# A change to a kernel

A Trainium2 kernel in raw Bass. Each change is traced through the code before it is run; then its result is given, and at the end why.

## The inputs

From the reference program:

~~~python
D_MODEL = 1024
BATCH = 1
SEQ = 256
DEPTH = 2
CHUNK = 64
N_MIXERS = 2
MLSTM_HEADS = 4
MLSTM_DK = 128
MLSTM_DV = 256
CONV_W = 4
POOL_WINDOWS = (2, 4, 8, 16)
POOL_GROUPS = 4
POOL_GW = D_MODEL // POOL_GROUPS
MEM_LEN = 256
XATTN_HEADS = 4
XATTN_HD = D_MODEL // XATTN_HEADS
D_FF = 4 * D_MODEL
N_A = (DEPTH + 1) // 2
N_B = DEPTH // 2
ALPHA = (2 * DEPTH) ** 0.25
BETA = (8 * DEPTH) ** -0.25
LN_EPS = 1e-5
DEPTH_2 = 1
N_DIFF_HEADS = 4
DIFF_HEAD_DIM = 64
DIFF_WIDTH = N_DIFF_HEADS * 2 * DIFF_HEAD_DIM
N_MLA_HEADS = 4
MLA_NOPE_DIM = 128
MLA_ROPE_DIM = 64
MLA_QK_DIM = MLA_NOPE_DIM + MLA_ROPE_DIM
MLA_V_DIM = 128
MLA_Q_RANK = 384
MLA_KV_RANK = 256
MLA_WIDTH = N_MLA_HEADS * MLA_V_DIM
MIX_WIDTH = DIFF_WIDTH + MLA_WIDTH
IN_WIDTH = 3 * DIFF_WIDTH + MLA_Q_RANK + MLA_KV_RANK + MLA_ROPE_DIM
IN_SPLITS = [DIFF_WIDTH, 2 * DIFF_WIDTH, 3 * DIFF_WIDTH,
             3 * DIFF_WIDTH + MLA_Q_RANK, 3 * DIFF_WIDTH + MLA_Q_RANK + MLA_KV_RANK]
N_MOD = 6
EPS = 1e-6
def setup_inputs(seed=0):
    out = dict(first_inputs(seed))
    for name, value in second_inputs(seed + 1).items():
        if name != "x":
            out[name + "_2"] = value
    return out
def setup_inputs(seed=0):
    import zlib
    import numpy as np
    out = dict(_drawn_inputs(seed))
    spreads = {}
    factors = {'mlstm_norm_g': 8.0,
     'pool_scale': 8.0,
     'mlp_b1': 6.071,
     'mlp_b2': 3.276,
     'lambda_q1_2': 3.104,
     'g_q_lat_2': 4.933}
    for name, (base, spread) in spreads.items():
        noise = np.random.default_rng([zlib.crc32(name.encode()), seed]).standard_normal(out[name].shape)
        drawn = base * np.exp(spread * noise) if base else spread * noise
        out[name] = __import__('jax').numpy.asarray(drawn.astype(out[name].dtype))
    for name, factor in factors.items():
        out[name] = (out[name] * factor).astype(out[name].dtype)
    return out
~~~

## The kernel

This version passes the check below. Parts that the changes do not touch are left out, as marked.

~~~python
import math
from contextlib import ExitStack
import numpy as np
import concourse.bass as bass
from concourse import mybir
F32 = mybir.dt.float32
F32R = mybir.dt.float32r
ACT = mybir.ActivationFunctionType
ALU = mybir.AluOpType
AX = mybir.AxisListType.X
ALPHA = 4 ** 0.25
LN_EPS = 1e-5
EPS = 1e-6
NEG = -1e30
NR = 4
NS = 4
CH = 2048
# ... lines 18 to 22 left out
class Count:
    known = False
    def __init__(self, sem):
        self.sem, self.at, self.n = sem, {}, 0
    def add(self, key):
        self.n += 1
        assert self.at.setdefault(key, self.n) == self.n, key
        return self.sem
# ... lines 31 to 33 left out
class Steps:
    def __init__(self, sem):
        self.sem, self.n = sem, 0
    def add(self):
        self.n += 1
        return self.sem
# ... lines 40 to 42 left out
    def then_inc(self, sem, by=1):
        return self
    def __getattr__(self, name):
        return lambda *a, **k: self
def chunk_list(I):
# ... lines 48 to 50 left out
    def add(name, src, a, b):
        out.append((name, src, a, b))
# ... lines 53 to 65 left out
    ada = [(k, c) for k in range(8) for c in range(3)]
# ... lines 67 to 117 left out
def build_program(nc, I, out):
    ctx = ExitStack()
    with ctx:
        def sb(name, shape, dt=F32):
            return ctx.enter_context(nc.sbuf_tensor(name, shape, dt))
        def sem(name):
            return ctx.enter_context(nc.semaphore(name))
        counts = []
        def count(name):
            counts.append(Count(sem(name)))
            return counts[-1]
        RAW = [sb(f"raw{i}", [128, CH]) for i in range(NR)]
        WH = [sb(f"wh{i}", [128, CH], F32R) for i in range(NS)]
        WL = [sb(f"wl{i}", [128, CH], F32R) for i in range(NS)]
        X = sb("X", [128, 2, 1024])
        U = sb("U", [128, 2, 1024])
        S = sb("S", [128, 8, 256])
        XH = sb("XH", [128, 8, 256], F32R)
        XL = sb("XL", [128, 8, 256], F32R)
# ... lines 137 to 147 left out
        YB = [ctx.enter_context(nc.psum_tensor(f"YB{i}", [128, 512], F32)) for i in range(4)]
        WB = [ctx.enter_context(nc.psum_tensor(f"WB{i}", [128, 512], F32)) for i in range(4)]
# ... lines 150 to 157 left out
        halves = lambda w: w.rearrange("p (f c) -> p f c", f=2)
# ... lines 159 to 183 left out
        PB = [TMP[:, 1024 + 512 * n:1536 + 512 * n] for n in range(2)]
# ... lines 185 to 197 left out
        PTS = [Uf[:, 1536:1920], AR[:, 5504:5888]]
# ... lines 199 to 213 left out
        LB = BV[1][:, 640:896].rearrange("p (n c) -> p n c", n=4)
        LAM = cols("lam", 4)
        JX = {"mix": [KV[:, 2048:3072], KV[:, 3072:4096]]}
        JX["ffn"] = JX["out"] = [AR[:, 0:1024], AR[:, 1024:2048]]
# ... lines 218 to 224 stand in the diff
        landed = lambda n: (s_raw[n % NR], 16 * (n // NR + 1))
        ends, freed, bank_of, bv_of = {}, {}, {}, {}
        d_idn, d_rows, d_gates, d_tab, d_mem, d_mod, d_wm, d_tb, d_lam, d_out0, d_out1 = (
            sem("in_" + n) for n in "idn rows gates tab mem mod wm tb lam out0 out1".split())
        d_x = [sem(f"in_x{t}") for t in range(2)]
        d_bv = [sem(f"in_bv{n}") for n in range(2)]
        w_hi, w_lo, w_ada, w_pool = (count(n) for n in "w_hi w_lo w_ada w_pool".split())
        pe_turn, pe_front, pe_mlstm, pe_rows, pe_xa, pe_mlp, pe_pool, pe_mod, pe_mix, pe_ffn = (
# ... lines 233 to 240 stand in the diff
        def tensor(e):
            used, holder = [0], [None] * 4
            def bank(key):
                i = used[0] % 4
# ... lines 245 to 250 left out
            def fm(m, a, b, off, o, xh=XH, xl=XL, hi=None, lo=None):
                H, L = WH[m % NS], WL[m % NS]
                at = lambda k: slice(k * b + off, k * b + off + 128)
                e.wait_ge(*w_hi[m])
                for k in range(a):
                    if hi:
                        hi(k)
                    e.matmul(o, H[:, at(k)], xh[:, k, :], start=k == 0, stop=False)
                e.wait_ge(*w_lo[m])
# ... lines 260 to 266 left out
            def tm(m, a, b, c0, c1, o, t, k0, start, stop, xh=XH, xl=XL, hi=None, lo=None, pick=None, amid=None):
                tk = slice(128 * t, 128 * t + 128)
                pick = pick or (lambda w, k: w[:, k * b + c0:k * b + c1])
                H, L = WH[m % NS], WL[m % NS]
                e.wait_ge(*w_hi[m])
                for k in range(a):
                    if hi:
                        hi(k)
                    e.matmul(o, xh[:, k0 + k, tk], pick(H, k), start=start and k == 0, stop=False)
                if amid:
                    amid()
                e.wait_ge(*w_lo[m])
                for k in range(a):
                    e.matmul(o, xh[:, k0 + k, tk], pick(L, k), start=False, stop=False)
                for k in range(a):
                    if lo:
                        lo(k)
                    f = e.matmul(o, xl[:, k0 + k, tk], pick(H, k), start=False, stop=stop and k == a - 1)
                return f
# ... lines 286 to 306 left out
            def pair(s, names, cnt, free):
# ... lines 308 to 316 left out
                def first(n, t):
                    hi = ln_hi(s, t) if n == 0 else None
# ... lines 319 to 360 left out
            for j in range(4):
                m, W = M["in", j], bank(("in", j))
                for f in range(2):
                    p = fm(m, 8, 256, 128 * f, W[:, 256 * f:256 * f + 256],
                           hi=x_hi if j == f == 0 else None, lo=x_lo if j == f == 0 else None)
# ... lines 366 to 415 left out
            def keys(j):
                m, W = M["mk", j], bank(("mk", j))
                for f in range(2):
                    p = fm(m, 8, 256, 128 * f, W[:, 256 * f:256 * f + 256],
                           hi=mt_hi if j == f == 0 else None, lo=mt_lo if j == f == 0 else None)
                p.then_inc(pe_mlstm.add(("mk", j)))
                ends[m] = pe_mlstm["mk", j]
# ... lines 423 to 499 left out
            def xattn(i, s, after):
# ... lines 501 to 518 left out
                def turned(h):
                    W = bank(("xt", i, h))
                    P = halves(PB[h % 2])
# ... lines 522 to 563 left out
            def mlp(i, s, late=None):
                def x(j):
                    return (halves(FH[j % 2]), halves(FL[j % 2]), 0, lambda t, k: e.wait_ge(*act_mlp["h", i, j]),
                            lambda t, k: e.wait_ge(*dve_mlp["h", i, j]))
                def free(t, nb):
                    return act_mlp["ct", i, nb] if t == 0 else dve_ln["u", s, t, nb]
                def up(j):
# ... lines 571 to 574 left out
                    ends[m] = pe_mlp["w1", i, j]
                def down(js):
                    rows(f"w2{i}", js[0], [("w2", i, n) for n in js], [x(n) for n in js], js[0] == 0, js[-1] == 15,
                         free if js[0] == 0 else None)
                pair(s, [("w1", i, 0), ("w1", i, 1)], pe_mlp, lambda n: dve_ln["u", s, 0, n])
# ... lines 580 to 586 left out
                if late:
                    late()
                down([14, 15])
            xattn(0, "00", "01")
            mlp(0, "01")
# ... lines 592 to 598 stand in the diff
                        e.wait_ge(*dve_ln["x", "02", t, k // 4])
                    o = ws[k // 2][:, 256 * (k % 2):256 * (k % 2) + 256]
                    if t == 0:
                        p = e.matmul(o[:, 0:128], X[:, 0, 128 * k:128 * k + 128], wm(k // 2, 0, 128),
                                     start=True, stop=True)
# ... lines 604 to 607 left out
                                     start=False, stop=True)
                    if k % 2:
                        p.then_inc(pe_pool.add((t, k // 2)))
                for g in range(4):
                    if g % 2 == 0:
# ... lines 613 to 624 stand in the diff
                for k in range(16):
                    c = 24 * n + k
                    p = e.matmul(o[:, 2 * k:2 * k + 2], MOD[:, 128 * c:128 * c + 128], ONE[:, 0:2], start=True, stop=True)
                p.then_inc(pe_mod.add(("mc", n)))
            def late():
                e.wait_ge(*w_ada[N["ada", 7, 2]])
                e.wait_ge(*dve_mod["one"])
                modulation(0, bank("mod"))
            mlp(1, "11", late)
            for n in range(2):
                for h in range(2):
                    if n == h == 1:
                        ln_turn("mix", 0, 0)
                        ln_turn("mix", 0, 1)
                    e.wait_ge(*dve_ln["u", "12", n, h])
                    src = (2048, 5120)[n] + 512 * h
                    e.matmul(YB[2 * n + h][:, :], ONE, MOD[:, src:src + 512], start=True, stop=True
# ... lines 642 to 644 left out
            def latent(name, width, Y, t, free, amid=None):
                e.wait_ge(*free)
                for kh in range(2):
                    m = M[name, kh]
                    new = name == "kl"
                    p = tm(m, 4, width, 0, width, Y[:, 0:width], t, 4 * kh, kh == 0, kh == 1,
                           hi=ln_hi("mix", t, 4 * kh) if new else None, lo=ln_lo("mix", t, 4 * kh) if new else None,
# ... lines 652 to 734 left out
            def diff_v(h):
                W, P = bank(("do", h)), PTS[h % 2]
# ... lines 737 to 762 left out
            def mla_v(h):
                W, P = bank(("mo", h)), PTS[h % 2]
# ... lines 765 to 770 left out
            def xo(b):
                if b < 2:
                    hi = lambda t, k: e.wait_ge(*act_mix["xd", b])
                    lo = lambda t, k: e.wait_ge(*dve_mix["xd", b])
                else:
                    hi = lambda t, k: e.wait_ge(*act_mix["mo", 2 * b - 4 + k])
                    lo = lambda t, k: e.wait_ge(*dve_mix["mo", 2 * b - 4 + k])
# ... lines 778 to 802 left out
            def down(js):
                def free(t, nb):
                    return dve_mix["gated", 1, nb] if t else dve_ffn["u", 0] if nb else act_ffn["g", 0]
                rows("down", js[0], [("down", n) for n in js],
                     [(halves(FH[n % 2]), halves(FL[n % 2]), 0, lambda t, k, n=n: e.wait_ge(*act_ffn["h", n]),
                       lambda t, k, n=n: e.wait_ge(*dve_ffn["h", n])) for n in js], js[0] == 0, js[-1] == 10,
# ... lines 809 to 820 left out
        def scalar(e):
            at, steps_ = [0], Steps(act_own)
            def hi_to(m):
                while at[0] < len(mms) and at[0] <= m:
                    k = at[0]
                    at[0] += 1
                    n = mms[k]
                    name, _, a, b = chunks[n]
                    raw, w = RAW[n % NR], WH[k % NS]
# ... lines 830 to 837 stand in the diff
                    else:
                        f = e.copy(w[:, 0:a * b], raw[:, 0:a * b])
                    f.then_inc(w_hi.add(k))
            def wait_own():
                e.wait_ge(*steps_.now())
            def blocks(key, q, t, n, cnt, wait, H=XH, L=XL):
                e.wait_ge(*wait)
                w = bank_of.get(key, WB[0])[:, 0:128 * n].rearrange("p (k c) -> p k c", k=n)
                e.copy(H[:, 4 * q:4 * q + n, 128 * t:128 * t + 128], w).then_inc(cnt.add(key))
            for t in range(2):
                for q in range(2):
                    blocks(("x", t, q), q, t, 4, act_front, pe_turn["x", t, q])
                if t == 0:
                    hi_to(0)
            for j in range(4):
                hi_to(M["in", j] + 3)
                W = bank_of.get(("in", j), WB[0])
                e.wait_ge(*pe_front["in", j])
                e.copy(QP[:, 2 * j:2 * j + 2, 3:259], halves(W[:, :])).then_inc(act_front.add(("qp", j)))
                freed["in", j] = act_front["qp", j]
                if j == 0:
                    W = bank_of.get("cols", WB[0])
                    e.wait_ge(*pe_front["cols"])
                    e.copy(PC[:, :], W[:, 0:278]).then_inc(act_front.add("pc"))
                    freed["cols"] = act_front["pc"]
                    e.wait_ge(d_gates, 48)
                    e.wait_ge(*dve_zero["gates"])
                    e.copy(GH[:, :, 0:4], GRAW[:, :, 0:4])
                    e.copy(GH[:, :, 32:36], GRAW[:, :, 4:8]).then_inc(act_front.add("gates"))
                if j == 2:
                    e.wait_ge(*dve_front["abs"])
                    e.activation(G[3], G[2], ACT.Exp, scale=-1.0).then_inc(steps_.add())
                    wait_own()
                    e.activation(G[4], G[3], ACT.Ln, bias=1.0).then_inc(act_front.add("ln"))
            e.wait_ge(*dve_front["bM"])
            e.activation(GT[32:36, :], G[2], ACT.Exp, scale=-1.0).then_inc(act_front.add("em"))
            e.activation(CACT, PC[:, C_C:C_C + 8], ACT.Silu).then_inc(act_front.add("cact"))
            e.wait_ge(*dve_zero["v1"])
            for j in range(4):
# ... lines 877 to 886 left out
                if j == 0 or j == 2:
                    e.wait_ge(*dve_front["conv", j // 2 * 2 + 1])
# ... lines 889 to 899 left out
            for q in range(4):
                if q == 2:
                    e.wait_ge(*dve_front["mem", 1])
                e.copy(XH[:, 2 * q:2 * q + 2, :], S[:, 2 * q:2 * q + 2, :]).then_inc(act_mlstm.add(("mt", q)))
            def keys(j):
                hi_to(M["mk", j] + 3)
                W = bank_of.get(("mk", j), WB[0])
                e.wait_ge(*pe_mlstm["mk", j])
                e.copy(KT[:, 2 * j:2 * j + 2, :], halves(W[:, :])).then_inc(act_mlstm.add(("mk", j)))
                freed["mk", j] = act_mlstm["mk", j]
            def head_a(h):
                D = DT[h % 2]
                if h == 0:
                    e.wait_ge(*dve_front["uc"])
                e.wait_ge(*dve_mlstm["d", h])
# ... lines 915 to 917 left out
            def head_c(h):
                for t in range(2):
                    Y, w = YB[(2 * h + t) % 4], cols(("hc", h, t), 4)
                    e.wait_ge(*dve_mlstm["den", h, t])
                    e.activation(JK, Y[:, 0:256], ACT.Square, scale=w[:, 1:2], accum_out=w[:, 2:3]
                                 ).then_inc(act_mlstm.add(("sq", h, t)))
            def mem_values(j):
                hi_to(M["mv", j, 1] + 3)
                for t in range(2):
                    W = bank_of.get(("mv", j, t), WB[0])
# ... lines 928 to 936 stand in the diff
            head_a(2)
            head_c(1)
            keys(3)
            head_a(3)
            head_c(2)
            def y_blocks(q):
                for t in range(2):
                    W = bank_of.get(("y", t, q), WB[0])
                    e.wait_ge(*pe_turn["y", t, q])
                    for n in range(4):
                        k = 4 * q + n
                        f = e.activation((XH[:, k] if q else YH[:, k])[:, 128 * t:128 * t + 128],
# ... lines 949 to 958 left out
            def norm(s, g, b, between):
                for t in range(2):
                    tk = slice(128 * t, 128 * t + 128)
                    for q in range(4):
# ... lines 963 to 965 left out
                        e.wait_ge(*pe_turn["ln", s, t, q])
# ... lines 967 to 972 left out
                        e.copy(XH[:, 2 * q:2 * q + 2, tk], S[:, 2 * q:2 * q + 2, tk]
                               ).then_inc(act_ln.add(("hi", s, t, q)))
                    if t == 0:
                        between()
            def ln(i, j, m):
                s = f"{i}{j}"
                for t in range(2):
                    for h in range(2):
                        W = bank_of.get(("ln", s, t, h), WB[0])
                        e.wait_ge(*pe_turn["ln", s, t, h])
                        e.copy(XH[:, 4 * h:4 * h + 4, 128 * t:128 * t + 128],
                               W[:, :].rearrange("p (k c) -> p k c", k=4)).then_inc(act_ln.add(("hi", s, t, h)))
                    if t == 0:
                        hi_to(m)
# ... lines 987 to 1043 left out
            def mlp(i, R0):
                pair_out([("w1", i, 0), ("w1", i, 1)], act_mlp, i)
                for j in range(16):
# ... lines 1047 to 1058 left out
                    if j > 1:
                        e.wait_ge(*dve_mlp["h", i, j - 2])
                    e.activation(RS, R, ACT.Square).then_inc(act_mlp.add(("s", i, j)))
                    if j > 1:
                        hi_to(M["w2", i, j - 2] + 3)
                        e.wait_ge(*ends.get(M["w2", i, j - 2], (act_own, 1)))
                    e.wait_ge(*act_mlp["s", i, j])
                    e.copy(FH[j % 2], RS).then_inc(act_mlp.add(("h", i, j)))
                hi_to(M["w2", i, 14] + 3)
            ln(0, 0, M["wout", 3] + 3)
            xattn(0)
            ln(0, 1, M["wo", 0, 3] + 3)
            mlp(0, TMP)
            for t in range(2):
                tk = slice(128 * t, 128 * t + 128)
# ... lines 1074 to 1083 stand in the diff
            def rms_half(s, t, h):
                cs = slice(512 * h, 512 * h + 512)
                e.activation(JX[s][t][:, cs], X[:, t, cs], ACT.Square, scale=1 / 32, accum_out=cols(("rms", s, t), 4)[:, h:h + 1]
                             ).then_inc(act_ln.add(("ms", s, t, h)))
            def gate_rows(n, h):
                e.wait_ge(*pe_mod["g", n, h])
                e.copy(GB[:, n, 512 * h:512 * h + 512], YB[2 * n + h][:, :]).then_inc(act_mod.add(("g", n, h)))
            def mix_half(t):
                for h in range(2):
                    e.wait_ge(*dve_ln["x", "12", t, h])
                    rms_half("mix", t, h)
            def mix_between():
                gate_rows(1, 1)
                hi_to(M["w2", 1, 15] + 4)
# ... lines 1098 to 1102 left out
            e.wait_ge(*dve_mod["mc", 0])
# ... lines 1104 to 1122 left out
            def dv(kh):
                hi_to(M["dv", kh] + 3)
                if kh == 1:
                    for t in range(2):
                        e.wait_ge(*pe_mix["dv", t])
                        e.copy(DV[:, t, :], YB[t][:, :]).then_inc(act_mix.add(("dv", t)))
# ... lines 1129 to 1242 left out
            def high(j):
                e.wait_ge(*dve_ffn["u", j])
                if j > 1:
                    e.wait_ge(*ends.get(M["down", j - 2], (act_own, 1)))
                e.copy(FH[j % 2], SU[j % 2]).then_inc(act_ffn.add(("h", j)))
            hi_to(M["gate", 0] + 3)
            e.wait_ge(*pe_ffn["pair", "gate", 0])
            e.activation(SG[0], YB[0][:, :], ACT.Silu).then_inc(act_ffn.add(("g", 0)))
# ... lines 1251 to 1254 left out
            e.copy(FH[0], W[:, :]).then_inc(act_ffn.add(("h", 0)))
# ... lines 1256 to 1264 left out
            for t in range(2):
                for h in range(2):
                    e.wait_ge(*dve_ffn["gated", t, h])
                    rms_half("out", t, h)
                cs = slice(512, 1024)
                e.wait_ge(*dve_ffn["out", t, 1])
                e.dma_start(out[0, 128 * t:128 * t + 128, cs], U[:, t, cs]).then_inc(d_out1, 16)
        def vector(e):
# ... lines 1273 to 1276 left out
            def lo_to(m):
                while at[0] < len(chunks) and at[1] <= m:
                    n = at[0]
                    at[0] += 1
                    name, _, a, b = chunks[n]
                    raw = RAW[n % NR]
                    if name[0] == "ada":
                        _, k, c = name
                        acc = MOD[:, 2048 * c:2048 * c + 2048]
                        e.wait_ge(*landed(n))
                        if k == 0 and c == 0:
                            e.wait_ge(*act_front["cact"])
                            e.wait_ge(d_mod, 16)
                        if k > 0:
# ... lines 1291 to 1296 stand in the diff
                    H, L = WH[m_ % NS], WL[m_ % NS]
                    e.wait_ge(*w_hi[m_])
                    if name[0] == "qup":
                        for (h, s), (l, _) in zip(qup_parts(H, raw), qup_parts(L, raw)):
                            f = e.tensor_tensor(l, s, h.bitcast(F32), ALU.subtract)
                    else:
                        f = e.tensor_tensor(L[:, 0:a * b], raw[:, 0:a * b], H[:, 0:a * b].bitcast(F32), ALU.subtract)
                    f.then_inc(w_lo.add(m_))
            e.memset(GH.bitcast(F32), 0.0)
            e.memset(GL.bitcast(F32), 0.0).then_inc(dve_zero.add("gates"))
            e.memset(QP[:, :, 0:3], 0.0).then_inc(dve_zero.add("qp"))
            e.memset(V1[:, :, :, 256:258], 1.0).then_inc(dve_zero.add("v1"))
            e.memset(GT[0:64, :], 0.0).then_inc(dve_zero.add("gt"))
            for t in range(2):
                for q in range(2):
                    W = bank_of.get(("x", t, q), WB[0])
                    tk = slice(128 * t, 128 * t + 128)
                    e.wait_ge(*act_front["x", t, q])
                    e.tensor_tensor(XL[:, 4 * q:4 * q + 4, tk], W[:, :].rearrange("p (k c) -> p k c", k=4),
                                    XH[:, 4 * q:4 * q + 4, tk].bitcast(F32), ALU.subtract
                                    ).then_inc(dve_front.add(("x", t, q)))
# ... lines 1318 to 1320 left out
            def conv(j):
                e.wait_ge(*act_front["qp", j])
                e.wait_ge(*dve_zero["qp"])
                if j == 0:
                    e.wait_ge(*act_front["pc"])
                for f in range(2):
# ... lines 1327 to 1334 left out
                    p.then_inc(dve_front.add(("conv", j) if f else ("conv0", j)))
            for j in range(4):
                lo_to(M["in", j] + 3)
                if j == 0:
# ... lines 1339 to 1342 left out
                    p.then_inc(dve_front.add("gates"))
# ... lines 1344 to 1366 left out
            for j in range(4):
# ... lines 1368 to 1377 left out
                if j == 2:
                    for t in range(2):
                        e.wait_ge(*pe_turn["mem", t, 1])
                        W = bank_of.get(("mem", t, 1), WB[0])
                        e.tensor_copy(S[:, 4:8, 128 * t:128 * t + 128], W[:, :].rearrange("p (k c) -> p k c", k=4)
                                      ).then_inc(dve_front.add(("mem", t)))
                        freed["mem", t, 1] = dve_front["mem", t]
            for q in range(4):
                e.wait_ge(*act_mlstm["mt", q])
                e.tensor_tensor(XL[:, 2 * q:2 * q + 2, :], S[:, 2 * q:2 * q + 2, :],
                                XH[:, 2 * q:2 * q + 2, :].bitcast(F32), ALU.subtract
                                ).then_inc(dve_mlstm.add(("mt", q)))
            def head_a(h):
# ... lines 1391 to 1396 left out
                if h > 1:
                    e.wait_ge(*dve_mlstm["sc", h - 2])
                e.scalar_tensor_tensor(D[:, 0:256], W[:, 0:256], -1.0, MSK[:, :], ALU.mult, ALU.add)
                e.scalar_tensor_tensor(D[:, 256:384], W[:, 128:256], -1.0, MSK[:, 0:128], ALU.mult, ALU.add
                                       ).then_inc(dve_mlstm.add(("d", h)))
# ... lines 1402 to 1407 left out
                e.scalar_tensor_tensor(SC[h % 2], W[:, 0:384], 128 ** -0.5, D, ALU.mult, ALU.mult
                                       ).then_inc(dve_mlstm.add(("sc", h)))
                freed["sw", h] = dve_mlstm["sc", h]
            def head_c(h):
                for t in range(2):
                    Y, w = YB[(2 * h + t) % 4], cols(("hc", h, t), 4)
# ... lines 1414 to 1417 left out
                    e.reciprocal(w[:, 1:2], w[:, 0:1]).then_inc(dve_mlstm.add(("den", h, t)))
                    e.wait_ge(*po_mlstm["r", h, t])
                    if h == t == 0:
                        e.wait_ge(*act_front["vo", 3, 1])
# ... lines 1422 to 1430 stand in the diff
            head_a(2)
            head_c(1)
            lo_to(M["mk", 3] + 3)
            head_a(3)
            head_c(2)
            lo_to(M["mv", 0, 1] + 3)
            head_c(3)
            def y_blocks(q):
                for t in range(2):
                    tk = slice(128 * t, 128 * t + 128)
                    W = bank_of.get(("y", t, q), WB[0])
                    e.wait_ge(*act_y["y", t, q])
                    for n in range(4):
                        k = 4 * q + n
                        H, L = (XH, XL) if q else (YH, YL)
                        p = e.scalar_tensor_tensor(L[:, k, tk], W[:, 128 * n:128 * n + 128],
                                                   PC[:, C_NG + k:C_NG + k + 1], H[:, k, tk].bitcast(F32),
                                                   ALU.mult, ALU.subtract)
                    p.then_inc(dve_y.add(("y", t, q)))
# ... lines 1450 to 1455 left out
            def evac(s, t, q, g, b):
                tk = slice(128 * t, 128 * t + 128)
                W = bank_of.get(("ln", s, t, q), WB[0])
                e.wait_ge(*pe_turn["ln", s, t, q])
                for n, k in enumerate((2 * q, 2 * q + 1)):
                    p = e.tensor_scalar(S[:, k, tk], W[:, 128 * n:128 * n + 128], g(k), b(k), ALU.mult, ALU.add)
                p.then_inc(dve_ln.add(("s", s, t, q)))
                freed["ln", s, t, q] = dve_ln["s", s, t, q]
                e.wait_ge(*dve_ln["s", s, t, q])
                e.tensor_copy(XH[:, 2 * q:2 * q + 2, tk], S[:, 2 * q:2 * q + 2, tk]).then_inc(dve_ln.add(("hi", s, t, q)))
            def rms_low(s, t, q):
                tk = slice(128 * t, 128 * t + 128)
                e.wait_ge(*(dve_ln if on_dve(t, q) else act_ln)["hi", s, t, q])
                e.tensor_tensor(XL[:, 2 * q:2 * q + 2, tk], S[:, 2 * q:2 * q + 2, tk],
                                XH[:, 2 * q:2 * q + 2, tk].bitcast(F32), ALU.subtract
                                ).then_inc(dve_ln.add(("lo", s, t, q)))
            def rms_turn(s, stage, z, g, b):
# ... lines 1473 to 1483 left out
                z(1, 0)
                z(1, 1)
                evac(s, 1, 1, g, b)
                evac(s, 1, 3, g, b)
                for q in range(4):
                    rms_low(s, 1, q)
            class Norm:
                def __init__(self, i, j, rows, x_in):
                    self.s, self.rows, self.x_in = f"{i}{j}", rows, x_in
                    self.g, self.g_in = bv_of.get(("g", self.s), (0, (d_bv[0], 16)))
                    self.b, self.b_in = bv_of.get(("b", self.s), (1, (d_bv[1], 16)))
                def head(self, t, h):
                    s, cs = self.s, slice(512 * h, 512 * h + 512)
                    e.wait_ge(*self.x_in(t, h))
                    e.wait_ge(*pe_rows[self.rows, t, h])
                    e.scalar_tensor_tensor(U[:, t, cs], X[:, t, cs], ALPHA, YB[2 * t + h][:, :], ALU.mult, ALU.add
                                           ).then_inc(dve_ln.add(("u", s, t, h)))
                    e.wait_ge(*dve_ln["u", s, t, h])
                    e.bn_stats(BN[:, t, 6 * h:6 * h + 6], U[:, t, cs]).then_inc(steps_.add())
                    if h == 1:
                        e.wait_ge(*steps_.now())
                        step(e.bn_aggr(BN[:, t, 12:14], BN[:, t, 0:12]))
                        e.tensor_scalar(BN[:, t, 13:14], BN[:, t, 13:14], LN_EPS, None, ALU.add
                                        ).then_inc(dve_ln.add(("var", s, t)))
                def centre(self, t, h):
                    s, cs = self.s, slice(512 * h, 512 * h + 512)
                    e.wait_ge(*self.g_in)
                    e.scalar_tensor_tensor(U[:, t, cs], U[:, t, cs], BN[:, t, 12:13], BV[self.g][:, cs],
                                           ALU.subtract, ALU.mult).then_inc(dve_ln.add(("c", s, t, h)))
                def scale(self, t, h):
                    s, cs = self.s, slice(512 * h, 512 * h + 512)
                    e.wait_ge(*self.b_in)
                    e.wait_ge(*po_ln["r", s, t])
                    e.wait_ge(*dve_ln["c", s, t, h])
                    e.scalar_tensor_tensor(X[:, t, cs], U[:, t, cs], BN[:, t, 14:15], BV[self.b][:, cs],
                                           ALU.mult, ALU.add).then_inc(dve_ln.add(("x", s, t, h)))
                def low(self, t, h):
                    s = self.s
                    W, at_ = bank_of.get(("ln", s, t, h), WB[0]), (slice(None), slice(4 * h, 4 * h + 4),
                                                                  slice(128 * t, 128 * t + 128))
                    e.wait_ge(*act_ln["hi", s, t, h])
                    e.tensor_tensor(XL[at_], W[:, :].rearrange("p (k c) -> p k c", k=4), XH[at_].bitcast(F32),
                                    ALU.subtract).then_inc(dve_ln.add(("lo", s, t, h)))
                    freed["ln", s, t, h] = dve_ln["lo", s, t, h]
# ... lines 1528 to 1548 left out
            def xattn(i):
                def q(h):
                    lo_to(M["wq", i, h] + 3)
                def scores(h):
# ... lines 1553 to 1555 left out
                    e.tensor_scalar(w[:, 0:2], w[:, 0:2], -1 / 16, None, ALU.mult).then_inc(dve_xa.add(("max", i, h)))
                    e.wait_ge(*act_xa["e", i, h])
                    step(e.reciprocal(w[:, 4:6], w[:, 2:4]))
                    for t in range(2):
                        P = PB[h % 2][:, 256 * t:256 * t + 256]
                        p = e.tensor_scalar(P, P, w[:, 4 + t:5 + t], None, ALU.mult)
                    p.then_inc(dve_xa.add(("p", i, h)))
                def values(h):
                    W = bank_of.get(("xv", i, h), WB[0])
                    e.wait_ge(*act_xa["o", i, h])
                    e.tensor_tensor(XL[:, 2 * h:2 * h + 2, :], halves(W[:, :]),
                                    XH[:, 2 * h:2 * h + 2, :].bitcast(F32), ALU.subtract
                                    ).then_inc(dve_xa.add(("o", i, h)))
# ... lines 1569 to 1583 left out
            def mlp(i, R0, late=None):
                for n in range(2):
                    lo_to(M["w1", i, n] + 3)
                for j in range(16):
# ... lines 1588 to 1593 left out
                    e.tensor_tensor(FL[j % 2], RS, FH[j % 2].bitcast(F32), ALU.subtract
                                    ).then_inc(dve_mlp.add(("h", i, j)))
                    if 4 <= j < 8:
                        n, b_in = bv_of.get(("b2", i), (0, (d_bv[0], 16)))
                        t, h = divmod(j - 4, 2)
                        cs = slice(512 * h, 512 * h + 512)
                        e.wait_ge(*b_in)
                        e.scalar_tensor_tensor(X[:, t, cs], BV[n][:, cs], 1 / ALPHA, X[:, t, cs], ALU.mult, ALU.add
                                               ).then_inc(dve_mlp.add(("b2", i, t, h)))
                if late:
                    late()
                lo_to(M["w2", i, 14] + 3)
            layer_norm(0, 0, "wout", lambda t, h: (d_x[t], 16))
            lo_to(M["wout", 3] + 3)
            xattn(0)
# ... lines 1609 to 1640 stand in the diff
            e.wait_ge(*pe_xa["v", 1, 3])
            e.memset(ONE, 1.0).then_inc(dve_mod.add("one"))
            def modulation_out(n, o):
                a, g = 16 * n, (C_GM, C_GF)[n]
                e.wait_ge(*pe_mod["mc", n])
                e.tensor_copy(MC[:, a:a + 16], o[:, 0:32].rearrange("p (n a) -> p n a", a=2)[:, :, 0]
                              ).then_inc(dve_mod.add(("mcc", n)))
                e.wait_ge(*dve_mod["mcc", n])
                e.scalar_tensor_tensor(MC[:, a + 8:a + 16], MC[:, a + 8:a + 16], 1.0, PC[:, g:g + 8],
                                       ALU.add, ALU.mult).then_inc(dve_mod.add(("mc", n)))
            def late():
                modulation_out(0, bank_of.get("mod", WB[0]))
                freed["mod"] = dve_mod["mcc", 0]
            mlp(1, KV, late)
            n12 = Norm(1, 2, "w21", lambda t, h: dve_mlp["b2", 1, t, h])
            def rms_z(s, t, h):
                cs = slice(512 * h, 512 * h + 512)
                e.wait_ge(*po_ln["r", s, t])
                e.tensor_scalar(U[:, t, cs], X[:, t, cs], cols(("rms", s, t), 4)[:, 3:4], None, ALU.mult
                                ).then_inc(dve_ln.add(("z", s, t, h)))
# ... lines 1661 to 1696 left out
            def latents(_):
                for name, n, H, L, c in (("lk", 2, LKH, LKL, C_GK), ("lq", 3, LQH, LQL, C_GQ)):
                    for t in range(2):
                        W, tk = bank_of.get((name, t), WB[0]), slice(128 * t, 128 * t + 128)
# ... lines 1701 to 1748 left out
            def diff_s(h):
# ... lines 1750 to 1760 left out
                w2 = w[:, 0:8].rearrange("p (m c) -> p m c", m=2)[:, :, 2:4]
# ... lines 1762 to 1859 left out
        def gpsimd(e):
# ... lines 1861 to 1921 left out
            f.then_inc(w_pool.add("scaled"))
# ... lines 1923 to 1935 left out
            e.wait_ge(*po_ln["r", "mix", 1])
# ... lines 1937 to 1939 left out
            e.memset(KPE[0:64, 1, :], 0.0).then_inc(po_mix.add("zero"))
            e.wait_ge(*po_mix["zero"])
# ... lines 1942 to 1952 left out
            rms_stats("ffn")
            users[:] = [dve_ln["z", "ffn", 1, 1]] * 2
            bvec("final", I["g_final_2"])
            rms_stats("out")
        def sync(e):
            def load(n):
# ... lines 1959 to 1965 stand in the diff
                e.dma_start(dst, src).then_inc(s_raw[n % NR], 16)
            vec = lambda v: v.rearrange("(k c) -> k c", c=128)
            mat = lambda v: v.rearrange("i (k c) -> (i k) c", c=128)
            lnr = lambda v: v.rearrange("i j (k c) -> (i j k) c", c=128)
# ... lines 1970 to 1986 left out
            for n in range(2, len(chunks)):
                if n == N["kl", 0] + 8:
                    e.wait_ge(*pe_mod["mc", 1])
                    e.wait_ge(*dve_ln["x", "12", 1, 1])
# ... lines 1991 to 1996 left out
            for t in range(2):
                e.wait_ge(*dve_ffn["out", t, 0])
# ... lines 1999 to 2058 left out
~~~

## The check

Each version is built for the chip and then run in the instruction-level simulator with its race detector on. The run must end, and the outputs must be finite and agree with the reference within bounds. A version can fail by a data race, a semaphore race, a deadlock, NaN or inf, wrong values, a read of memory that it has not written, or a refusal by the build. The simulator fills memory that was never written with NaN and refuses most reads of bytes that still belong to an earlier tile.

## Change 1, to the kernel above

~~~diff
--- before.py
+++ after.py
@@ -218,7 +218,7 @@
         SG = [AR[:, 1024 * n:1024 * n + 512] for n in range(2)]
         SU = [AR[:, 1024 * n + 512:1024 * n + 1024] for n in range(2)]
         chunks = chunk_list(I)
-        mms = [n for n, c in enumerate(chunks) if c[0][0] != "ada"]
+        mms = [n for n, c in enumerate(chunks) if c[0][0] not in ("ada", "pool")]
         N = {c[0]: n for n, c in enumerate(chunks)}
         M = {chunks[n][0]: m for m, n in enumerate(mms)}
         s_raw = [sem(f"raw_in{i}") for i in range(NR)]
@@ -233,8 +233,8 @@
             count("pe_" + n) for n in "turn front mlstm rows xa mlp pool mod mix ffn".split())
         act_front, act_mlstm, act_y, act_ln, act_xa, act_mlp, act_pool, act_mod, act_mix, act_ffn = (
             count("act_" + n) for n in "front mlstm y ln xa mlp pool mod mix ffn".split())
-        dve_zero, dve_front, dve_mlstm, dve_y, dve_ln, dve_xa, dve_mlp, dve_pool, dve_mod, dve_mix, dve_ffn = (
-            count("dve_" + n) for n in "zero front mlstm y ln xa mlp pool mod mix ffn".split())
+        dve_zero, dve_front, dve_mlstm, dve_y, dve_ln, dve_xa, dve_mlp, dve_mod, dve_mix, dve_ffn = (
+            count("dve_" + n) for n in "zero front mlstm y ln xa mlp mod mix ffn".split())
         po_front, po_mlstm, po_ln, po_mod, po_mix = (
             count("po_" + n) for n in "front mlstm ln mod mix".split())
         act_own, dve_own, po_own = (sem(n + "_own") for n in ("act", "dve", "po"))
@@ -592,7 +592,7 @@
             wm = lambda g, a, c: WM[:, 272 * g + a:272 * g + c]
             ws = [bank(("pool", n)) for n in range(4)]
             e.wait_ge(d_wm, 16)
-            m = M["pool",]
+            P = RAW[N["pool",] % NR]
             for t in range(2):
                 for k in range(8):
                     if k % 4 == 0:
@@ -613,12 +613,15 @@
                         e.wait_ge(*dve_ln["u", "02", t, g // 2])
                     if t == 1 and g == 3:
                         ln_turn("10", 0, 0)
-                    p = tm(m, 2, 256, 512 * g, 512 * g + 256, YB[2 * t + g // 2][:, 256 * (g % 2):256 * (g % 2) + 256],
-                           t, 2 * g, True, True, hi=lambda k: e.wait_ge(*act_pool[t, g]),
-                           lo=lambda k: e.wait_ge(*dve_pool[t, g]))
+                    if t == g == 0:
+                        e.wait_ge(*w_pool["scaled"])
+                    e.wait_ge(*act_pool[t, g])
+                    for k in range(2):
+                        p = e.matmul(YB[2 * t + g // 2][:, 256 * (g % 2):256 * (g % 2) + 256],
+                                     S[:, 2 * g + k, 128 * t:128 * t + 128],
+                                     P[:, 512 * g + 256 * k:512 * g + 256 * k + 256], start=k == 0, stop=k == 1)
                     if g % 2:
                         p.then_inc(pe_rows.add(("pool", t, g // 2)))
-            ends[m] = pe_rows["pool", 1, 1]
             ln_turn("10", 0, 1)
             xattn(1, "10", "11")
             def modulation(n, o):
@@ -830,8 +833,6 @@
                     e.wait_ge(*landed(n))
                     if k >= NS:
                         e.wait_ge(*ends.get(k - NS, (act_own, 1)))
-                    if name == ("pool",):
-                        e.wait_ge(*w_pool["scaled"])
                     if name[0] == "qup":
                         for o, s in qup_parts(w, raw):
                             f = e.copy(o, s)
@@ -928,9 +929,9 @@
                     e.wait_ge(*pe_mlstm["mv", j, t])
                     e.copy(VM[:, t, 512 * j:512 * j + 512], W[:, :]).then_inc(act_mlstm.add(("mv", j, t)))
                     freed["mv", j, t] = act_mlstm["mv", j, t]
-            keys(0)
             head_a(0)
             head_a(1)
+            keys(0)
             keys(1)
             head_c(0)
             keys(2)
@@ -1074,10 +1075,9 @@
                 for g in range(4):
                     e.wait_ge(*pe_pool[t, g])
                     W = bank_of.get(("pool", g), WB[0])
-                    e.copy(XH[:, 2 * g:2 * g + 2, tk], halves(W[:, :])[:, :, tk]).then_inc(act_pool.add((t, g)))
-                if t == 0:
-                    hi_to(M["pool",] + 2)
-            ln(1, 0, M["pool",] + 3)
+                    e.copy(S[:, 2 * g:2 * g + 2, tk], halves(W[:, :])[:, :, tk]).then_inc(act_pool.add((t, g)))
+                    freed["pool", g] = act_pool[t, g]
+            ln(1, 0, M["w2", 0, 15] + 3)
             xattn(1)
             ln(1, 1, M["wo", 1, 3] + 3)
             mlp(1, KV)
@@ -1291,6 +1291,8 @@
                             e.wait_ge(*w_ada[N["ada", k - 1, c]])
                         e.scalar_tensor_tensor(acc, raw[:, :], CACT[:, k:k + 1], acc, ALU.mult, ALU.add
                                                ).then_inc(w_ada.add(n))
+                        continue
+                    if name == ("pool",):
                         continue
                     m_ = at[1]
                     at[1] += 1
@@ -1422,9 +1424,9 @@
                     e.scalar_tensor_tensor(U[:, t, 256 * h:256 * h + 256], Y[:, 0:256], w[:, 3:4],
                                            OG[:, t, 256 * h:256 * h + 256], ALU.mult, ALU.mult
                                            ).then_inc(dve_y.add(("u", h, t)))
-            lo_to(M["mk", 0] + 3)
             head_a(0)
             head_a(1)
+            lo_to(M["mk", 0] + 3)
             lo_to(M["mk", 1] + 3)
             head_c(0)
             lo_to(M["mk", 2] + 3)
@@ -1609,32 +1611,21 @@
             layer_norm(0, 1, "wo0", lambda t, h: dve_ln["x", "00", t, h])
             lo_to(M["wo", 0, 3] + 3)
             mlp(0, TMP)
-            def pool_lows(t):
-                tk = slice(128 * t, 128 * t + 128)
-                for g in range(4):
-                    W = bank_of.get(("pool", g), WB[0])
-                    e.wait_ge(*act_pool[t, g])
-                    e.tensor_tensor(XL[:, 2 * g:2 * g + 2, tk], halves(W[:, :])[:, :, tk],
-                                    XH[:, 2 * g:2 * g + 2, tk].bitcast(F32), ALU.subtract).then_inc(dve_pool.add((t, g)))
-                    freed["pool", g] = dve_pool[t, g]
             n02 = Norm(0, 2, "w20", lambda t, h: dve_mlp["b2", 0, t, h])
             n02.head(0, 0)
             n02.head(0, 1)
             n02.first()
             n02.head(1, 0)
             n02.head(1, 1)
-            pool_lows(0)
             for h in range(2):
                 n02.centre(1, h)
                 n02.scale(1, h)
             n10 = Norm(1, 0, "pool", lambda t, h: dve_ln["x", "02", t, h])
             n10.head(0, 0)
-            pool_lows(1)
             n10.head(0, 1)
             n10.first()
-            lo_to(M["pool",] + 2)
             n10.second()
-            lo_to(M["pool",] + 3)
+            lo_to(M["w2", 0, 15] + 3)
             xattn(1)
             layer_norm(1, 1, "wo1", lambda t, h: dve_ln["x", "10", t, h])
             lo_to(M["wo", 1, 3] + 3)
@@ -1959,7 +1950,8 @@
                 _, src, a, b = chunks[n]
                 if n >= NR:
                     before = chunks[n - NR][0]
-                    e.wait_ge(*(w_ada[n - NR] if before[0] == "ada" else w_lo[M[before]]))
+                    e.wait_ge(*(w_ada[n - NR] if before[0] == "ada" else
+                                pe_rows["pool", 1, 1] if before[0] == "pool" else w_lo[M[before]]))
                 dst = RAW[n % NR][:, 0:a * b]
                 if len(src.shape) == 3:
                     dst = dst.rearrange("p (a b) -> p a b", a=a)
~~~

### Trace

1. Hunks in order.
 - (a) `mms` drops "pool", so M shifts down by one after w2,0,15. WH/WL slots are m % 4, while RAW slots stay n % 4.
 - (b) The `dve_pool` count goes, on both sides of the assignment.
 - (c) PE: `m` becomes `P = RAW[N["pool",] % NR]`.
 - (d) PE: `tm` becomes two fp32 matmuls from S and P into YB, with waits on `w_pool["scaled"]` and `act_pool`. `ends[m]` goes.
 - (e) ACT `hi_to`: the wait on scaled goes.
 - (f) ACT: `keys(0)` moves behind `head_a(1)`.
 - (g) ACT: pool blocks go to S instead of XH, ACT sets `freed["pool", g]`, and the `hi_to` targets change.
 - (h) DVE `lo_to`: the pool chunk is skipped.
 - (i) DVE: `lo_to(M["mk", 0] + 3)` moves behind `head_a(1)`.
 - (j) DVE: `pool_lows` goes, and the `lo_to` targets change.
 - (k) sync: reuse of pool's RAW slot waits on `pe_rows["pool", 1, 1]`.

2. Names (a, b). Both tuples in (b) lose one name and one word: eleven names and eleven words become ten and ten. The printed uses of `dve_pool` sat in the `tm` lambda and `pool_lows`, both removed. The printed uses of `M["pool",]` sat in `m`, `hi_to`, `ln(1, 0, ...)` and `lo_to`, all replaced. In (k) the branch for `before[0] == "pool"` is taken before `M[before]` is evaluated. Left-out lines could still use either name; nothing printed does.

3. Operands (c, d). Old weight columns were `w[:, k*256 + 512g : k*256 + 512g + 256]`; new ones are `P[:, 512g + 256k : 512g + 256k + 256]`, the same. For g = 3, k = 1 the slice is 1792:2048, inside CH = 2048. Old stationary was `xh[:, 2g+k, tk]`; new is `S[:, 2g+k, 128t:128t+128]`, also the same. S and RAW are both F32, so no operand mixes F32R with F32, and the depthwise matmul from X and WM is already of plain kind. Output is 128 x 256 fp32, half a bank. Start at k = 0 and stop at k = 1 form one closed group. The g = 1 group in the other half of the same bank clears the bits of g = 0, but that group has finished and its data stays. The numbers are the full fp32 product in place of three split products, so precision does not fall.

4. Who writes P? sync lands the chunk, and gpsimd's last scaling instruction carries `w_pool.add("scaled")`. PE waits for it at t = g = 0, before its first read of P, and later reads follow on the same queue. The wait gpsimd does on landing is in left-out lines, but ACT previously relied on the same count.
 Who overwrites P? Chunk N_pool + 4 takes the same slot, and sync now waits on `pe_rows["pool", 1, 1]`. That key is added at t = 1, g = 3 on the last matmul, and matmuls complete in program order, so all sixteen reads are covered.

5. S: write and read. ACT writes `S[:, 2g:2g+2, tk]` and increments `act_pool[t, g]`; PE waits on `act_pool[t, g]` right before reading `2g, 2g+1` at tk. RAW closed. Earlier printed S readers were the mt copies on ACT and the mt subtraction on DVE. PE waited on `dve_mlstm["mt", q]` through `mt_lo` for the keys, long before `pe_pool`, which ACT waits on; that orders both. The next printed writers of S are `evac` and the ACT branch of `norm`, behind `pe_turn["ln", "mix", ...]`, issued on PE after mlp(1). If TMP or another scratch in left-out lines aliases S, its mlp(0) readers also precede PE's down([14, 15]), which precedes `pe_pool`.

6. PSUM banks: does removal of the DVE read leave a collision? ACT reads columns tk of both halves of bank g; PE at t = 1 writes columns 128:256 of the same banks. Before reaching t = 1, PE has waited on `act_pool[0, 0]` to `act_pool[0, 3]`, so ACT has left all four. `freed["pool", g]` ends at `act_pool[1, g]`, the last reader. The first reuse is `ln_turn("10", 0, 0)` at t = 1, g = 3, whose bank needs `act_pool[1, 0]`; ACT issues that without needing the ln turn. No cycle.

7. XH/XL without the pool use. ln(1, 0) copies into XH after `pe_turn["ln", "10", ...]`, behind every mlp(0) matmul in PE order. The XL write in `low` waits on that copy. No reader remains.

8. Chunk pipeline near pool. Suppose w2,0,15 is chunk p-1, pool p, wq,1,0 p+1. mlp(0) ends with `hi_to(M["w2", 0, 14] + 3)`, now wq,1,1 instead of wq,1,0. Chunk p+2 needs slot p-2 (w2,0,14), released by its `w_lo`. WH needs the end of index w2,0,13, the same distance as before. ln(1, 0) then reaches w2,0,15 + 3 = wq,1,2, chunk p+3, whose slot comes from w2,0,15. DVE reaches the same target after `n10.second()`. Chunk p+4 (wq,1,3) is first demanded in xattn(1), after ACT has issued all pool copies and after DVE has used the pool rows. No cycle in that order. If two or more ada chunks stood between p and wq,1,1, the latter would need slot p, while ACT would be blocked before its pool copies: a deadlock. The placement is in left-out lines 67 to 117.

9. `lo_to` with the skip. For pool, at[0] advances, at[1] does not, and `continue` precedes `m_ = at[1]`. Index m_ stays aligned with `mms`, so w_lo keys match M. The ada branch has its own `continue`, still inside the ada block.

10. Moved keys (f, i). The vo loop presumably fills up to mk,2, in left-out lines; `M["mk", 0] + 3` is mk,3. With `head_a` first, DVE waits for the scores of heads 0 and 1 before handling mk,3 and any ada chunk ahead of it. Could PE need the mk,0 bank freed for head 1's scores? ACT's `head_a` visibly waits on `dve_mlstm["d", h]`, and then ACT reaches `keys(0)`. Its `hi_to` waits for mk,3 to land, which needs slot n-4: a done vo chunk if no ada is interleaved, otherwise possibly an ada chunk that DVE reaches only after `head_a(1)`. A cycle needs both an unlucky bank order and ada there. PE's order of keys and scores is left out. KT, D and SC keep their own waits, so the move adds no race.

11. Weighing. Data flow, banks and slot reuse all close in print. The riskiest new access is PE's direct read of RAW; `pe_rows["pool", 1, 1]` in sync closes its reuse and `w_pool["scaled"]` its first read. The only residue is a deadlock through ada placement or PE's key order, which no printed line shows. The forecast is a pass.

Verdict before the run: it passes the check (chance of passing: 73 in 100).

### Result

The version failed with a data race.

~~~text
RaceCondition: Single-core race (core 0)
WRITE(X) without proper synchronization with prior op READ(X) which is PE instruction #2423, but this WRITE is only synchronized with PE instructions through #2421.
Prior Instruction I-6660 :  PE Matmult out=[dt.float32@WB3_set+128:[[512, 128], [1, 16]]] in=[dt.float32@AR_set+7808:[[8800, 128], [1, 16]], dt.float32@X_set:[[2048, 128], [1, 128]]] start_tensor_calc=False stop_tensor_calc=True tile_size=(128, 128) tile_position=(0, 0) 
Current Instruction I-2620 : DVE TensorScalarPtr wait:S[dve_ln]>=54 out=[dt.float32@X_set:[[2048, 128], [1, 512]]] in=[dt.float32@U_set:[[2048, 128], [1, 512]], dt.float32@BN_set+14:[[32, 128], [1, 1]], dt.float32@bv1_set:[[1024, 128], [1, 512]]] op0=AluOpType.mult reverse0=False op1=AluOpType.add reverse1=False apply_transpose=False is_tensor_scalar_addr=False is_scalar_tensor_tensor=True is_tensor_tensor_scan=False negate_second_output=False  update:S[dve_ln]++1
~~~

## Trying a fix

The message sets a DVE write of `X[:, 0, 0:512]`, the output of `scale(0, 0)` likely reached through `n10.first()`, against PE #2423. That matmul reads `X[:, 0, 0:128]` into columns 128:144 of a pool bank: the second token tile's window reaching back into the first. DVE's `wait:S[dve_ln]>=54` is its own centre step. Its waits reach only PE #2421, since the `n10` heads wait for `pe_rows["pool", 0, h]`, issued before the t = 1 window matmuls. Formerly `pool_lows(1)` waited on `act_pool[1, g]`, which follows `pe_pool[1, g]`; deleting that call set the race off. DVE must see the last window matmul finish before it overwrites tile 0. `pe_pool[1, 3]` covers all eight k and both halves; a wait in the shared `scale` would burden the other norms.

~~~diff
--- before.py
+++ after.py
@@ -1624,4 +1624,5 @@
             n10.head(0, 0)
             n10.head(0, 1)
+            e.wait_ge(*pe_pool[1, 3])
             n10.first()
             n10.second()
~~~

The wait precedes both tile-0 scale writes and follows every window read of that tile. PE needs `dve_ln["x", "02", 1, h]` and the ACT copies of t = 0 to get there, and DVE has already issued its part, so no cycle appears. No count changes. The later write of tile 1 stays behind `pe_rows["pool", 1, h]`. What remains is a second fault hidden behind this one, perhaps an alias of S or the new chunk order; a pass is likely. Chance of passing: 85 in 100.

The patched version passed the check.

The run confirms that the wait ends the race and adds no deadlock; the patched version was not run on a chip. The patch cures the fault with slightly coarse order: the write of half 0 needs only `pe_pool[1, 1]`, and any centre step in `first()` writes `U`, not X, and needs neither count. That `first()` holds the tile 0 writes is inferred from left-out lines.

## Why change 1 failed

A write over a buffer, in place or not, must be ordered after the last read of the old value on every other engine. The skill's overview calls the engines independent and unsynchronised access to the same memory a real hazard, so a chip could be harmed too: if DVE came first, PE would take normalised values into the pool.

The trace in hindsight. Step 1 noted "`pool_lows` goes", but no later step listed the waits that went with it. Step 6 asked only "does removal of the DVE read leave a collision?" and examined PSUM banks. Steps 4 and 5 followed the new reads of P and S, and step 7 looked at XH and XL. X, which `n10` rewrites in place, was named only in step 3, for the kind of its matmul, and its reads were never checked against later writes. So step 11's "Data flow, banks and slot reuse all close in print" was false, and so was its claim that the only residue was a deadlock.

The printed code was enough to call for the check, though the t = 1 operands and the body of `first()` are left out. The `t == 0` branch reads `X[:, 0, 128 * k:128 * k + 128]`, and `p.then_inc(pe_pool.add((t, k // 2)))` shows a second round of window matmuls after the rows of t = 0. A possible reach of that round back to tile 0 called for a check against `scalar_tensor_tensor(X[:, t, cs], ...)` in `scale`. The deadlock doubts of steps 8 and 10 did not appear in the patched version, which keeps those moves.

To carry over. When a block is removed from an engine's stream, list each wait in it and ask which later reads and writes relied on it, on that engine or, through the counts it raises, on another, including for buffers the block never touched. A wait can go where another one still gives the same order. Here a wait for PSUM results of tile 1 also protected X of tile 0.
